# A change to a kernel

A Trainium2 kernel in Tile. Each change is traced through the code before it is run; then its result is given, and at the end why.

## The inputs

From the reference program:

~~~python
D_MODEL = 1024
BATCH = 1
SEQ = 1024
DEPTH = 1
HEAD_DIM = 64
ATTN_HEADS_PER_GROUP = 8
DILATED_GROUPS = ((128, 1), (512, 4), (2048, 16))
N_GROUPS = 3
ATTN_WIDTH = ATTN_HEADS_PER_GROUP * HEAD_DIM
N_ATTN_HEADS = N_GROUPS * ATTN_HEADS_PER_GROUP
QBLOCK = 128
N_BUCKETS = 32
MAX_DISTANCE = 2048
RWKV_HEADS = 8
RWKV_HEAD_SIZE = 64
RWKV_WIDTH = RWKV_HEADS * RWKV_HEAD_SIZE
DECAY_LORA = 64
AAA_LORA = 64
GN_EPS = 64e-5
RMS_EPS = 1e-6
QKV_COLS = 3 * N_GROUPS * ATTN_WIDTH
OFF_ATTN_GATE = QKV_COLS
OFF_RWKV = OFF_ATTN_GATE + ATTN_WIDTH
RWKV_SHIFT_COLS = 3 * RWKV_WIDTH + DECAY_LORA + AAA_LORA
OFF_RWKV_GATE = OFF_RWKV + RWKV_SHIFT_COLS
OFF_MERGE = OFF_RWKV_GATE + RWKV_WIDTH
IN_COLS = OFF_MERGE + 2 * D_MODEL
kernel_name = "hybrid_dilated_attn_rwkv7_gated_merge"
_drawn_inputs = setup_inputs
def setup_inputs(seed: int = 0) -> dict:
    key = jax.random.key(seed)
    ks = jax.random.split(key, 20)
    f32 = jnp.float32
    nrm = lambda k, shape: jax.random.normal(k, shape, f32)
    L = DEPTH
    return {
        "x": nrm(ks[0], (BATCH, SEQ, D_MODEL)),
        "pre_norm_gain": 1.0 + 0.05 * nrm(ks[1], (L, D_MODEL)),
        "w_in": nrm(ks[2], (L, D_MODEL, IN_COLS)) * D_MODEL ** -0.5,
        "rel_bias": 0.5 * nrm(ks[3], (N_BUCKETS, N_ATTN_HEADS)),
        "rwkv_shift_mix": jax.random.uniform(ks[4], (L, RWKV_SHIFT_COLS), f32),
        "rwkv_w0": jax.random.uniform(ks[5], (L, RWKV_WIDTH), f32, -6.0, 1.0),
        "rwkv_w_up": nrm(ks[6], (L, DECAY_LORA, RWKV_WIDTH)) * 0.5 * DECAY_LORA ** -0.5,
        "rwkv_a0": 0.5 * nrm(ks[7], (L, RWKV_WIDTH)),
        "rwkv_a_up": nrm(ks[8], (L, AAA_LORA, RWKV_WIDTH)) * 0.5 * AAA_LORA ** -0.5,
        "rwkv_k_k": 0.85 + 0.05 * nrm(ks[9], (L, RWKV_WIDTH)),
        "rwkv_k_a": 1.0 + 0.05 * nrm(ks[10], (L, RWKV_WIDTH)),
        "rwkv_r_k": 0.1 * nrm(ks[11], (L, RWKV_HEADS, RWKV_HEAD_SIZE)),
        "rwkv_ln_w": 1.0 + 0.05 * nrm(ks[12], (L, RWKV_WIDTH)),
        "rwkv_ln_b": 0.01 * nrm(ks[13], (L, RWKV_WIDTH)),
        "w_up_attn": nrm(ks[14], (L, ATTN_WIDTH, D_MODEL)) * ATTN_WIDTH ** -0.5,
        "w_up_rwkv": nrm(ks[15], (L, RWKV_WIDTH, D_MODEL)) * RWKV_WIDTH ** -0.5,
        "w_out": nrm(ks[16], (L, D_MODEL, D_MODEL)) * D_MODEL ** -0.5,
        "post_norm_gain": 1.0 + 0.05 * nrm(ks[17], (L, D_MODEL)),
    }
def setup_inputs(seed=0):
    import zlib
    import numpy as np
    out = dict(_drawn_inputs(seed))
    spreads = {}
    factors = {'rwkv_w_up': 3.391, 'rwkv_ln_b': 8.0}
    for name, (base, spread) in spreads.items():
        noise = np.random.default_rng([zlib.crc32(name.encode()), seed]).standard_normal(out[name].shape)
        drawn = base * np.exp(spread * noise) if base else spread * noise
        out[name] = __import__('jax').numpy.asarray(drawn.astype(out[name].dtype))
    for name, factor in factors.items():
        out[name] = (out[name] * factor).astype(out[name].dtype)
    return out
~~~

## The kernel

This version passes the check below. Parts that the changes do not touch are left out, as marked.

~~~python
import itertools
import math
from contextlib import ExitStack, nullcontext
import concourse.bass as bass
import concourse.tile as tile
from concourse import mybir
from concourse.masks import make_identity
from concourse._compat import with_exitstack
F32 = mybir.dt.float32
F32R = mybir.dt.float32r
AF = mybir.ActivationFunctionType
ALU = mybir.AluOpType
PSUM = bass.MemoryType.PSUM
DRAM = bass.MemoryType.DRAM
P = 128
S = 1024
D = 1024
KT = 8
HD = 64
NH = 8
NPAIR = 4
AW = 512
RW = 512
OFF_Z = 4608
OFF_R = 5120
OFF_WA = OFF_R + 3 * RW
OFF_ZR = 6784
OFF_GA = 7296
# ... lines 29 to 35 stand in the diff
HALF = 512
OFFS = 6000
ORDER = "prig"
YB = 2
BVB = 3
NFREE = 12
EARLY = 2
FILL = 48 * 13
CPS = SEG // C
KAPPA = math.exp(-0.5)
NEG = -1.0e30
GROUPS = ((128, 1), (512, 4), (2048, 16))
def attention_units():
    units, off = [], 0
    for n in range(8):
        w = 128 if n == 0 else 256
        units.append((0, n, 128 * n + 128 - w, w, off, 256 - w))
        off += w
    for n in range(8):
        w = 128 if n % 2 == 0 else 256
        units.append((1, n, 128 * n + 128 - w, w, off, 512 - w))
        off += w
    for n in range(8):
        units.append((2, n, 128 * n, 128, off, 512))
        off += 128
    return units, off
UNITS, L_COLS = attention_units()
GROUP_COLS = [sum(u[3] for u in UNITS if u[0] == g) for g in range(3)]
GROUP_BASE = [0, GROUP_COLS[0], GROUP_COLS[0] + GROUP_COLS[1]]
def constant_tables():
    import numpy as np
    onehot = np.zeros((32, 3, 384), np.float32)
    fill = np.full((1, 3, 384), NEG, np.float32)
    for g, (window, dil) in enumerate(GROUPS):
        steps = window // dil if g < 2 else 63
        rel = np.arange(steps + 1)
        d = rel * dil
        ratio = np.log(np.maximum(d, 1).astype(np.float32) / 16) / np.float32(math.log(2048 / 16))
        large = np.minimum(16 + (ratio * 16).astype(np.int32), 31)
# ... lines 75 to 89 stand in the diff
        self.hi_on_dve = False
        self.mark = None
    def load_split(self, src, kt, col0):
        nc = self.nc
        out = []
        for k0 in range(0, kt, 4):
            st = self.wst.tile([P, 4, P], F32, name="wstage", tag="wstage")
            nc.sync.dma_start(st, src[k0 * P:(k0 + 4) * P, col0:col0 + P].rearrange("(k p) c -> p k c", p=P))
            hi = self.whl.tile([P, 4, P], F32R, name="whi", tag="whi")
            lo = self.whl.tile([P, 4, P], F32R, name="wlo", tag="wlo")
            self.split(st, hi, lo)
            out += [(hi[:, k], lo[:, k]) for k in range(4)]
        return out
    def split(self, x, hi, lo):
        if self.hi_on_dve:
            self.nc.vector.tensor_copy(hi, x)
        else:
            self.nc.scalar.copy(hi, x)
        self.nc.gpsimd.tensor_tensor(lo, x, hi.bitcast(F32), ALU.subtract)
    def queued(self):
        return self.tc.issue_after(self.mark) if self.mark is not None else nullcontext()
    def proj(self, col0, evac, w=None):
        for _ in self.proj_steps(col0, evac, w):
            pass
    def proj_steps(self, col0, evac, w=None):
        nc = self.nc
        w = w or self.load_split(self.w_in, KT, col0)
        for half in range(2):
            ps = self.acc.tile([P, 512], F32, name="acc", tag="acc")
            hh, hl = self.hT[half]
            for k, (hi, lo) in enumerate(w):
                for j, (wt, x) in enumerate(((hi, hh), (hi, hl), (lo, hh))):
# ... lines 122 to 125 left out
    def span_steps(self, col0, span, evac):
        nc = self.nc
        w = self.load_split(self.w_in, KT, col0)
        ps = self.acc.tile([P, 512], F32, name="acc", tag="acc")
        part = lambda half, lo, k: self.hT[half][lo][:, k].rearrange("p (r i) -> p r i", i=64)[
            :, :, 32 * span:32 * span + 32]
        for k, (hi, lo) in enumerate(w):
            for j, (wt, x) in enumerate(((hi, 0), (hi, 1), (lo, 0))):
                yield
                with self.queued():
                    for half in range(2):
                        nc.tensor.matmul(ps[:, half * 256:half * 256 + 256], wt, part(half, x, k),
                                         start=k == 0 and j == 0 and half == 0, stop=k == KT - 1 and j == 2,
                                         skip_group_check=True)
# ... lines 140 to 154 left out
    def start(self):
# ... lines 156 to 161 left out
        self.acc = pool(name="accp", bufs=3, space=PSUM)
        self.dram = pool(name="dram", bufs=1, space=DRAM)
# ... lines 164 to 167 left out
        self.small = self.sstack.enter_context(tc.tile_pool(name="small", bufs=1))
        self.ident = cst.tile([P, P], F32, name="ident")
        make_identity(nc, self.ident)
# ... lines 171 to 179 left out
        with tc.tile_pool(name="xin", bufs=1) as xin, tc.tile_pool(name="xps", bufs=4, space=PSUM) as xps:
            tiles = []
            def load(t):
# ... lines 183 to 185 left out
                tiles.append(x)
# ... lines 187 to 190 left out
            for half in range(2):
                hh = self.hpool.tile([P, KT, 512], F32R, name=f"hh{half}")
                hl = self.hpool.tile([P, KT, 512], F32R, name=f"hl{half}")
                self.hT.append((hh, hl))
# ... lines 195 to 197 left out
                for j in range(4):
# ... lines 199 to 201 left out
                    sq = xin.tile([P, D], F32, name="sq", tag="sq", bufs=2)
                    st = xin.tile([P, 2], F32, name="st", tag="st", bufs=4)
                    if half:
                        nc.vector.tensor_tensor_reduce(sq, x, x, 1.0, 0.0, ALU.mult, ALU.add, st[:, 0:1])
                    else:
                        nc.scalar.activation(sq, x, AF.Square, accum_out=st[:, 0:1])
                    nc.scalar.activation(st[:, 1:2], st[:, 0:1], AF.Sqrt, bias=self.eps[:, 0:1], scale=1.0 / D)
                    nc.vector.reciprocal(st[:, 0:1], st[:, 1:2])
                    xn = xin.tile([P, D], F32, name="xn", tag="xn", bufs=5)
                    nc.vector.tensor_scalar(xn, x, st[:, 0:1], None, ALU.mult)
                    xs.append(xn)
                for k in range(KT):
                    ps = xps.tile([P, 512], F32, name="xT", tag="xT")
                    for j in range(4):
                        nc.tensor.transpose(ps[:, j * P:(j + 1) * P], xs[j][:, k * P:(k + 1) * P], self.ident)
                    nc.scalar.activation(hh[:, k], ps, AF.Copy, scale=self.gain[:, k:k + 1])
                    nc.vector.scalar_tensor_tensor(hl[:, k], ps, self.gain[:, k:k + 1], hh[:, k].bitcast(F32),
                                                   ALU.mult, ALU.subtract)
    def small_loads(self):
        nc, a = self.nc, self.a
        vecs = self.small.tile([P, 45], F32, name="vecs")
        used = [0]
        def cols(name, n):
            t = vecs[:, used[0]:used[0] + n]
            used[0] += n
            if name is None:
                return t
            src = a[name]
            if len(src.shape) == 3:
                src = src.rearrange("o h n -> o (h n)")
            nc.sync.dma_start(t, src.rearrange("o (k p) -> p (o k)", p=P))
            return t
        self.mix = cols("rwkv_shift_mix", 13)
        self.w0 = cols("rwkv_w0", 4)
        self.a0 = cols("rwkv_a0", 4)
        self.k_k = cols("rwkv_k_k", 4)
        self.k_a = cols("rwkv_k_a", 4)
        self.r_k = cols("rwkv_r_k", 4)
        self.ln_w = cols("rwkv_ln_w", 4)
        self.ln_b = cols("rwkv_ln_b", 4)
        self.k_a1 = cols(None, 4)
# ... lines 243 to 250 stand in the diff
        with tc.tile_pool(name="bs", bufs=1) as bs, tc.tile_pool(name="bps", bufs=2, space=PSUM) as bps:
            oh = bs.tile([32, 1152], F32, name="oh")
            nc.sync.dma_start(oh, a["onehot"])
            rb = bs.tile([32, 24], F32, name="rb")
            nc.sync.dma_start(rb, a["rel_bias"])
            fl = bs.tile([24, 1152], F32, name="fl")
            nc.sync.dma_start(fl, bass.AP(tensor=a["fill"].tensor, offset=a["fill"].offset, ap=[[0, 24], [1, 1152]]))
            bsb = bs.tile([24, 1152], F32, name="bsb")
            self.bias_r = self.dram.tile([24, 384], F32, name="bias_r")
            for g in range(3):
                ps = bps.tile([P, 512], F32, name="pb", tag="pb")
                c = slice(g * 384, g * 384 + 384)
                nc.tensor.matmul(ps[0:24, 0:384], rb, oh[:, c], start=True, stop=True)
                nc.vector.tensor_tensor(bsb[:, c], ps[0:24, 0:384], fl[:, c], ALU.add)
                nc.sync.dma_start(self.bias_r[g * 8:g * 8 + 8], bsb[g * 8:g * 8 + 8, c])
    def bias_rows(self, n):
        self.nc.sync.dma_start(self.bias_d[n], self.bias_r[n:n + 1].to_broadcast([P, 384]))
    def rwkv(self):
        nc, tc, a, cst = self.nc, self.tc, self.a, self.cst
        self.orw_d = self.dram.tile([NPAIR, P, S], F32, name="orw_d")
        self.szr_d = self.dram.tile([NPAIR, P, S], F32, name="szr_d")
        self.ga_d = self.dram.tile([KT, P, S], F32, name="ga_d")
        self.tb_d = self.dram.tile([KT, P, S], F32, name="tb_d")
        with ExitStack() as ctx:
            pool = lambda **k: ctx.enter_context(tc.tile_pool(**k))
            self.rc = rc = pool(name="rc", bufs=1)
            self.rw = pool(name="rw", bufs=1)
            self.ps_ch = pool(name="ps_ch", bufs=1, space=PSUM)
# ... lines 279 to 287 stand in the diff
            self.blk = rc.tile([P, P], F32, name="blk")
            nc.vector.memset(self.blk, 0.0)
            nc.vector.memset(self.blk[0:64, 0:64], 1.0)
            nc.vector.memset(self.blk[64:128, 64:128], 1.0)
            self.hs = rc.tile([P, NPAIR, 2 * NPAIR], F32, name="hs")
            nc.vector.memset(self.hs, 0.0)
            for p in range(NPAIR):
                for h in range(2):
                    nc.vector.memset(self.hs[h * 64:h * 64 + 64, p, 2 * p + h:2 * p + h + 1], 1.0)
            self.selp = rc.tile([2 * NPAIR, NPAIR, P], F32, name="selp")
            ps = self.ps_g.tile([P, NPAIR, SEG], F32, name="pg", tag="pg")
            for p in range(NPAIR):
                nc.tensor.transpose(ps[0:2 * NPAIR, p], self.hs[:, p], self.ident)
            nc.vector.tensor_copy(self.selp, ps[0:2 * NPAIR])
            self.mhalf = rc.tile([P, 1], F32, name="mhalf")
            nc.vector.memset(self.mhalf, -0.5)
            self.smask = rc.tile([P, NPAIR * SEG], F32, name="smask")
            nc.vector.memset(self.smask, 1.0)
# ... lines 306 to 318 stand in the diff
                d = self.t_("q").rearrange("p a t -> p (a t)")
                nc.gpsimd.tensor_tensor(d, raw[:, t0:t0 + 512], raw[:, t0 + 1:t0 + 513], ALU.subtract)
                nc.vector.scalar_tensor_tensor(self.wa[:, t0:t0 + 512], d, self.mix[:, 12:13],
                                               raw[:, t0 + 1:t0 + 513], ALU.mult, ALU.add)
            nc.scalar.activation(self.wa[0:64], self.wa[0:64], AF.Tanh)
            self.raw_d = self.dram.tile([3, NPAIR, P, 1 + S], F32, name="raw_d")
            zero = rc.tile([P, 3 * NPAIR], F32, name="zero")
            nc.vector.memset(zero, 0.0)
            nc.sync.dma_start(self.raw_d.rearrange("i p q t -> q (i p) t")[:, :, 0:1], zero[:, :, None])
            for f in self.span_chunks(0):
                for _ in f:
                    pass
            fill = self.span_chunks(1) + self.z_chunks() + [self.gate(d, 1) for d in range(KT)] + [
                self.gate(d, 0) for d in range(EARLY)]
            free, fill = itertools.chain(*fill[:NFREE]), itertools.chain(*fill[NFREE:])
            segs = []
            for i in range(2):
                segs.append(self.rwkv_inputs(i))
                self.rwkv_gram(segs[i])
            self.rwkv_rows(segs[0])
            for i in range(NSEG):
                with tc.high_priority():
                    steps = self.rwkv_chain(segs[i])
                with tc.high_priority(offset=OFFS):
                    for what in ORDER:
# ... lines 344 to 347 left out
                        if what == "i" and i + 2 < NSEG:
                            segs.append(self.rwkv_inputs(i + 2))
# ... lines 350 to 353 left out
                if i == 0:
                    for _ in free:
                        pass
                for u in range(n := FILL * (i + 1) // NSEG - FILL * i // NSEG):
                    self.mark = steps[u * len(steps) // n]
                    next(fill)
            for _ in fill:
# ... lines 361 to 364 left out
    def gate(self, d, g):
        nc = self.nc
        def evac(half, ps):
            t = self.ev.tile([P, 512], F32, name="tb", tag="zt")
            if g:
                nc.scalar.activation(t, ps, AF.Tanh, scale=0.5)
# ... lines 371 to 374 left out
    def span_chunks(self, span):
        nc = self.nc
        def chunk(p, i):
            def evac(ps):
                t = self.ev.tile([P, HALF], F32, name="rv", tag="zt")
                nc.scalar.copy(t.rearrange("p (i r) -> p r i", r=16), ps.rearrange("p (r i) -> p r i", i=32))
# ... lines 381 to 383 left out
    def by_head(self, q, floor):
        nc = self.nc
        n = 2 * NPAIR
        ps = self.ps_g.tile([P, NPAIR, SEG], F32, name="pg", tag="pg")
        for p in range(NPAIR):
            nc.tensor.matmul(ps[:, 0, 2 * p:2 * p + 2], q[:, p], self.hs[:, p, 2 * p:2 * p + 2], start=True, stop=True)
        rn = self.rw.tile([P, n], F32, name="rn", tag="rn", bufs=2)
        nc.vector.tensor_scalar(rn, ps[:, 0, 0:n], floor, None, ALU.max)
        nc.gpsimd.tensor_tensor(rn, rn, self.mhalf.to_broadcast([P, n]), ALU.pow)
        nc.tensor.transpose(ps[0:n, 1], rn, self.ident)
        rt = self.rw.tile([n, SEG], F32, name="rt", tag="rt")
        nc.vector.tensor_copy(rt, ps[0:n, 1])
        out = self.ps_g.tile([P, NPAIR, SEG], F32, name="pg", tag="pg")
# ... lines 397 to 399 left out
    def z_chunks(self):
        nc = self.nc
        def chunk(hp):
            def evac(half, ps):
                t = self.ev.tile([P, 512], F32, name="zt", tag="zt")
                nc.scalar.activation(t, ps, AF.Tanh, scale=0.5)
                nc.vector.scalar_tensor_tensor(t, t, 1.0, ps, ALU.add, ALU.mult)
# ... lines 407 to 409 left out
    def t_(self, tag, bufs=1):
        return self.rw.tile([P, NPAIR, SEG], F32, name=tag, tag=tag, bufs=bufs)
    def rwkv_inputs(self, s):
        nc = self.nc
        col = lambda t, p: t[:, p:p + 1]
        pairs = range(NPAIR)
        r, k, v = self.t_("r", 2), self.t_("k"), self.t_("v", 2)
        for i, (dst, m0) in enumerate(((r, 0), (k, 4), (v, 8))):
            raw = self.rw.tile([P, NPAIR, 1 + SEG], F32, name="raw", tag="raw", bufs=2)
            nc.sync.dma_start(raw, self.raw_d[i].rearrange("p q t -> q p t")[:, :, s * SEG:s * SEG + SEG + 1])
            d = self.t_("cm")
            nc.gpsimd.tensor_tensor(d, raw[:, :, 0:SEG], raw[:, :, 1:], ALU.subtract)
            for p in pairs:
                nc.vector.scalar_tensor_tensor(dst[:, p], d[:, p], self.mix[:, m0 + p:m0 + p + 1], raw[:, p, 1:],
                                               ALU.mult, ALU.add)
        sig, aa = self.t_("sig"), self.t_("aa")
        for lo, dst, b0 in ((0, sig, self.w0), (64, aa, self.a0)):
            ps = self.ps_g.tile([P, NPAIR, SEG], F32, name="pg", tag="pg")
            for p in pairs:
                nc.tensor.matmul(ps[:, p], self.waup[lo:lo + 64, p * P:(p + 1) * P],
                                 self.wa[lo:lo + 64, s * SEG:(s + 1) * SEG], start=True, stop=True)
            for p in pairs:
                nc.scalar.activation(dst[:, p], ps[:, p], AF.Tanh, bias=col(b0, p), scale=0.5)
        flat = lambda t: t.rearrange("p a t -> p (a t)")
        v4 = lambda t: t.rearrange("p a (c t) -> p a c t", t=C)
        c, cm = self.t_("c"), self.t_("cm")
        nc.vector.tensor_scalar(sig, sig, 1.0, None, ALU.add)
        nc.vector.tensor_tensor_scan(flat(c), self.smask, flat(sig), 0.0, ALU.mult, ALU.add)
        nc.gpsimd.tensor_tensor(cm, c, sig, ALU.subtract)
        q = self.t_("q")
        kk = self.t_("kk")
        for p in pairs:
            nc.scalar.activation(kk[:, p], k[:, p], AF.Copy, scale=col(self.k_k, p))
        nc.scalar.activation(q, kk, AF.Square)
        nc.vector.tensor_tensor(kk, kk, self.by_head(q, 1e-24), ALU.mult)
        ew, ewm, ei = self.t_("q"), cm, self.t_("sig")
        wc = self.rw.tile([P, NPAIR, CPS, 1], F32, name="wc", tag="wc", bufs=2)
        nc.scalar.activation(ew, c, AF.Exp, scale=-0.5 * KAPPA)
        nc.scalar.activation(ewm, cm, AF.Exp, scale=-0.5 * KAPPA)
        nc.scalar.activation(ei, c, AF.Exp, scale=0.5 * KAPPA)
        nc.vector.tensor_copy(wc, v4(ew)[:, :, :, C - 1:C])
        return dict(s=s, r=r, k=k, v=v, kk=kk, aa=aa, ew=ew, ewm=ewm, ei=ei, wc=wc)
    def rwkv_gram(self, sg):
        nc = self.nc
        s, r, k, kk, aa, ew, ewm, ei, wc = (sg[n] for n in ("s", "r", "k", "kk", "aa", "ew", "ewm", "ei", "wc"))
        col = lambda t, p: t[:, p:p + 1]
        pairs = range(NPAIR)
        v4 = lambda t: t.rearrange("p a (c t) -> p a c t", t=C)
        ar = self.rw.tile([P, NPAIR, CPS, 2 * C], F32, name="ar", tag="ar", bufs=3)
        bk = self.rw.tile([P, NPAIR, CPS, 2 * C], F32, name="bk", tag="bk")
        nc.gpsimd.tensor_tensor(ar[:, :, :, 0:C], v4(kk), v4(ewm), ALU.mult)
        nc.gpsimd.tensor_tensor(ar[:, :, :, C:], v4(r), v4(ew), ALU.mult)
        nc.vector.scalar_tensor_tensor(kk, aa, 1.0, kk, ALU.add, ALU.mult)
        nc.vector.scalar_tensor_tensor(bk[:, :, :, 0:C], v4(kk), 0.5, v4(ei), ALU.mult, ALU.mult)
        for p in pairs:
            nc.scalar.activation(aa[:, p], aa[:, p], AF.Identity, bias=col(self.k_a1, p), scale=col(self.k_a, p))
        nc.gpsimd.tensor_tensor(k, k, aa, ALU.mult)
        nc.gpsimd.tensor_tensor(bk[:, :, :, C:], v4(k), v4(ei), ALU.mult)
        bw = []
        for p0 in (0, 2):
            t = self.rw.tile([P, 2, CPS, 2 * C], F32, name="bw", tag=f"bw{p0}")
            nc.gpsimd.tensor_tensor(t, bk[:, p0:p0 + 2], wc[:, p0:p0 + 2].to_broadcast([P, 2, CPS, 2 * C]), ALU.mult)
            bw.append(t)
        for p in pairs:
# ... lines 474 to 534 stand in the diff
        nc.vector.tensor_tensor(bv, ps, v, ALU.mult)
        sg.update(bkt=bkt, uv=uv, bv=bv)
    def rwkv_chain(self, sg):
        nc = self.nc
# ... lines 539 to 579 stand in the diff
    def rwkv_post(self, sg):
        nc = self.nc
        yt = sg["yt"].rearrange("p a h c -> p (a h) c")
        n = 2 * NPAIR
        d = self.t_("d")
        dh = d.rearrange("p a (h c) -> p (a h) c", h=2)
        sm = self.rw.tile([P, n], F32, name="sm", tag="sm", bufs=2)
        nc.vector.tensor_reduce(sm, yt, mybir.AxisListType.X, ALU.add)
        nc.vector.tensor_scalar(sm, sm, -1.0 / HD, None, ALU.mult)
        nc.vector.tensor_tensor(dh, yt, sm[:, :, None].to_broadcast([P, n, HD]), ALU.add)
        nc.scalar.activation(yt, dh, AF.Square)
        nc.vector.tensor_reduce(sm, yt, mybir.AxisListType.X, ALU.add)
        nc.vector.tensor_scalar(sm, sm, 1.0 / HD, GN_EPS, ALU.mult, ALU.add)
        nc.gpsimd.tensor_tensor(sm, sm, self.mhalf.to_broadcast([P, n]), ALU.pow)
        nc.gpsimd.tensor_tensor(dh, dh, sm[:, :, None].to_broadcast([P, n, HD]), ALU.mult)
        ps = self.ps_g.tile([P, NPAIR, SEG], F32, name="pg", tag="pg")
        for p in range(NPAIR):
            nc.tensor.transpose(ps[:, p], d[:, p], self.ident)
        o = self.t_("ys")
        for p in range(NPAIR):
            nc.scalar.activation(o[:, p], ps[:, p], AF.Identity, bias=self.ln_b[:, p:p + 1], scale=self.ln_w[:, p:p + 1])
        nc.gpsimd.tensor_tensor(o, o, sg["bv"], ALU.add)
        t0 = sg["s"] * SEG
        nc.sync.dma_start(self.orw_d.rearrange("k p t -> p k t")[:, :, t0:t0 + SEG], o)
    def up_split(self, pool, k, src, name):
        hi = pool.tile([P, S], F32R, name=f"{name}h{k}", tag=f"{name}h{k}", bufs=1)
        lo = pool.tile([P, S], F32R, name=f"{name}l{k}", tag=f"{name}l{k}", bufs=1)
        self.split(src, hi, lo)
        return hi, lo
    def up(self, w, parts, d, evac):
        nc = self.nc
        w = self.load_split(w, NPAIR, d * P)
        for half in range(2):
            ps = self.acc.tile([P, 512], F32, name="acc", tag="acc")
            c = slice(half * 512, half * 512 + 512)
            for k, ((oh, ol), (hi, lo)) in enumerate(zip(parts, w)):
                nc.tensor.matmul(ps, hi, oh[:, c], start=k == 0, stop=False)
                nc.tensor.matmul(ps, hi, ol[:, c], start=False, stop=False)
                nc.tensor.matmul(ps, lo, oh[:, c], start=False, stop=k == NPAIR - 1)
            evac(half, ps)
    def attention(self):
        nc, tc, a, cst = self.nc, self.tc, self.a, self.cst
        self.oat_d = self.dram.tile([NPAIR, P, S], F32, name="oat_d")
        self.n_md = 0
        self.hi_on_dve = True
        with ExitStack() as ctx:
# ... lines 626 to 628 left out
            self.ae = ae = early.enter_context(tc.tile_pool(name="ae", bufs=1))
            self.ps_w = pool(name="ps_w", bufs=3, space=PSUM)
            self.ps_pv = pool(name="ps_pv", bufs=2, space=PSUM)
            self.bias = []
            for i in range(2):
                b = ae.tile([P, 640], F32, name=f"bias{i}")
                nc.vector.memset(b[:, 512:], NEG)
                self.bias.append(b)
            self.kl = [ae.tile([P, S], F32R, name=f"kl{h}") for h in range(2)]
# ... lines 638 to 643 left out
    def t4(self):
        return self.at.tile([P, S], F32, name="t4", tag="t4", bufs=3)
    def attn_pair(self, hp):
        nc = self.nc
        at = self.at
        for i in range(2):
            b = self.bias[i]
            for g in range(3):
                src = self.bias_d[g * 8 + 2 * hp + i]
                band = lambda off, rows, n: bass.AP(tensor=src.tensor, offset=src.offset + off, ap=[[383, rows], [1, n]])
# ... lines 654 to 658 left out
        st = self.ae.tile([P, 3, 2, 2, 8], F32, name="st", tag="st", bufs=2)
        nums = []
        for g in range(3):
            gi = (g + 2) % 3
            units = [u for u in UNITS if u[0] == g]
            tile = lambda name: self.ae.tile([P, S], F32R, name=name, tag=name)
            qs2, ks2, kl = [tile("q0"), tile("q1")], [tile("k0"), tile("k1")], self.kl
            own = (slice(0, 64), slice(64, 128))
            def queries(half, ps):
                for h in range(2):
                    a, b = own[h], own[1 - h]
                    hi, pv = self.gview(qs2[h][a], g, half), self.pview(ps[a], g)
                    nc.scalar.activation(hi, pv, AF.Copy, scale=0.125)
                    nc.vector.scalar_tensor_tensor(self.gview(qs2[h][b], g, half), pv, 0.125, hi.bitcast(F32),
                                                   ALU.mult, ALU.subtract)
            def keys(half, ps):
                for h in range(2):
                    a, b = own[h], own[1 - h]
                    hi, pv = self.gview(ks2[h][a], g, half), self.pview(ps[a], g)
                    nc.scalar.copy(hi, pv)
                    nc.gpsimd.tensor_copy(self.gview(ks2[h][b], g, half), hi.bitcast(F32))
                    nc.vector.tensor_tensor(self.gview(kl[h][a], g, half), pv, hi.bitcast(F32), ALU.subtract)
# ... lines 681 to 683 left out
            for h in range(2):
                l = self.ae.tile([P, max(GROUP_COLS)], F32, name=f"L{h}", tag=f"L{h}", bufs=2)
                L.append(l)
                for _, n, k0, w, l0, bo in units:
                    l0 -= GROUP_BASE[g]
                    ps = self.ps_w.tile([P, 512], F32, name="pw", tag="pw")
                    qc, kc = slice(128 * n, 128 * n + 128), slice(k0, k0 + w)
                    nc.tensor.matmul(ps[:, :w], qs2[h][:, qc], ks2[h][:, kc], start=True, stop=False)
                    nc.tensor.matmul(ps[:, :w], qs2[h][:, qc], kl[h][:, kc], start=False, stop=True)
                    nc.vector.tensor_tensor_reduce(l[:, l0:l0 + w], ps[:, :w], self.bias[h][:, bo:bo + w],
                                                   1.0, -3.0e38, ALU.add, ALU.max, st[:, gi, 0, h, n:n + 1])
                nm = self.ae.tile([P, 8], F32, name="nm", tag="nm", bufs=2)
                nc.vector.tensor_scalar(nm, st[:, gi, 0, h], -1.0, None, ALU.mult)
                for _, n, k0, w, l0, bo in units:
                    ls = l[:, l0 - GROUP_BASE[g]:l0 - GROUP_BASE[g] + w]
                    nc.scalar.activation(ls, ls, AF.Exp, bias=nm[:, n:n + 1], scale=1.0,
                                         accum_out=st[:, gi, 1, h, n:n + 1])
            if g == 2:
                wd = self.group_weights(st)
# ... lines 703 to 706 left out
            for b in range(2):
                ps = self.ps_w.tile([P, 512], F32, name="pw", tag="pw")
                for j in range(4):
                    nc.tensor.transpose(ps[:, j * P:(j + 1) * P], vt[:, (4 * b + j) * P:(4 * b + j + 1) * P], self.ident)
                p4 = ps.rearrange("p (t h c) -> p t h c", t=4, h=2)
                dh = v[:, 4 * b:4 * b + 4, :, 0:HD]
                nc.scalar.copy(dh, p4)
                nc.vector.tensor_tensor(v[:, 4 * b:4 * b + 4, :, HD:], p4, dh.bitcast(F32), ALU.subtract)
            num = at.tile([P, S], F32, name="num", tag=f"num{g}")
            nums.append(num)
# ... lines 717 to 721 left out
        for g in range(3):
            w = at.tile([P, S], F32, name="wb", tag="wb")
            for h in range(2):
                nc.sync.dma_start(w[h * 64:h * 64 + 64], wd[h, g:g + 1].to_broadcast([64, S]))
            if g == 0:
                r3 = lambda t: t.rearrange("p (r i) -> p r i", r=16)
                nc.vector.tensor_tensor(r3(o), nums[g].rearrange("p (i r) -> p r i", r=16), r3(w), ALU.mult)
                continue
# ... lines 730 to 732 left out
            nc.vector.tensor_tensor(w4, n, w4, ALU.mult)
            nc.vector.tensor_tensor(o, o, w, ALU.add)
        for half in range(2):
            c = slice(half * 512, half * 512 + 512)
            t = at.tile([P, 512], F32, name="tz", tag="wb")
            nc.scalar.activation(t, sz[:, c], AF.Tanh, scale=0.5)
            nc.vector.scalar_tensor_tensor(sz[:, c], t, 1.0, sz[:, c], ALU.add, ALU.mult)
            nc.vector.scalar_tensor_tensor(o[:, c], o[:, c], 0.5, sz[:, c], ALU.mult, ALU.mult)
        nc.sync.dma_start(self.oat_d[hp], o)
    def weighted_values(self, g, h, L, v, num):
        nc, at = self.nc, self.at
        keys = {}
        for _, n, k0, w, l0, bo in (u for u in UNITS if u[0] == g):
            for b in range(w // P):
                keys.setdefault(k0 // P + b, []).append((n, l0 - GROUP_BASE[g] + b * P))
        batches, room = [], 0
        for kb, qs in sorted(keys.items(), key=lambda e: (len(e[1]) < 2, e[0])):
            if room < len(qs):
                batches.append([])
                room = 4
            batches[-1].append((kb, qs))
            room -= len(qs)
        pv = [self.ps_pv.tile([P, 512], F32, name="pv", tag="pv") for _ in range(2)]
        left = [sum(n // 4 == half for qs in keys.values() for n, _ in qs) for half in range(2)]
        fresh = [True, True]
        for batch in batches:
            ps = self.ps_w.tile([P, 512], F32, name="pw", tag="pw")
            blocks = [q for _, qs in batch for q in qs]
            cw = len(blocks) * P
            for j, (n, l0) in enumerate(blocks):
                nc.tensor.transpose(ps[:, j * P:(j + 1) * P], L[:, l0:l0 + P], self.ident)
            ph = at.tile([P, 512], F32R, name="ph", tag="ph", bufs=2)
            pl = at.tile([P, 512], F32R, name="pl", tag="pl", bufs=2)
            nc.scalar.copy(ph[:, :cw], ps[:, :cw])
            nc.vector.tensor_tensor(pl[:, :cw], ps[:, :cw], ph[:, :cw].bitcast(F32), ALU.subtract)
            j = 0
            for kb, qs in batch:
                runs = [qs] if len({n // 4 for n, _ in qs}) == 1 else [[q] for q in qs]
                for run in runs:
                    half, c0, w = run[0][0] // 4, run[0][0] % 4 * P, len(run) * P
                    left[half] -= len(run)
                    cols = slice(j * P, j * P + w)
                    nc.tensor.matmul(pv[half][:, c0:c0 + w], v[:, kb, h], ph[:, cols], start=fresh[half], stop=False,
                                     skip_group_check=True)
                    nc.tensor.matmul(pv[half][0:64, c0:c0 + w], v[:, kb, h, 0:HD], pl[:, cols], start=False,
                                     stop=left[half] == 0, skip_group_check=True)
                    fresh[half] = False
                    j += len(run)
        rows = slice(h * 64, h * 64 + 64)
        for half in range(2):
            c = slice(half * 512, half * 512 + 512)
            nc.scalar.copy(num[rows, c], pv[half][64:128])
            nc.vector.tensor_tensor(num[rows, c], num[rows, c], pv[half][0:64], ALU.add)
    def group_weights(self, st):
        nc, at = self.nc, self.at
        ps = self.ps_w.tile([P, 512], F32, name="pw", tag="pw")
        nc.tensor.transpose(ps[0:96, 0:P], st.rearrange("p g s h n -> p (g s h n)"), self.ident)
# ... lines 790 to 807 left out
        m = at.tile([8, 4, 64], F32, name="gm", tag="gm")
# ... lines 809 to 837 left out
    def finish(self):
        nc, tc, a = self.nc, self.tc, self.a
        with ExitStack() as ctx:
# ... lines 841 to 854 left out
            part = lambda d, half, dt: fin.tile([P, 512], dt, name="ml", tag=f"ml{d}{half}")
            m = [[part(d, half, F32) for half in range(2)] for d in range(KT)]
            pg = fin.tile([P, D], F32, name="pgain")
            src = a["post_norm_gain"]
# ... lines 859 to 866 left out
            with tc.tile_pool(name="oatp", bufs=1, side="right") as op:
# ... lines 868 to 891 left out
            sums = fin.tile([P, 8, 4], F32, name="sums")
            first = fin.tile([P, 8, 512], F32, name="first")
            for half in range(2):
                wh, wl = (w0, w1)[half]
                for t in range(8):
                    st = sums[:, t]
# ... lines 898 to 902 left out
                    sq = quarter("sq")
# ... lines 904 to 920 left out
    def wout_part(self, w, cb, k0):
        hi, lo = w
        st = self.wst.tile([P, 4, P], F32, name="wstage", tag="wstage")
# ... lines 924 to 956 left out
~~~

## The check

Each version is built for the chip and then run in the instruction-level simulator with its race detector on. The run must end, and the outputs must be finite and agree with the reference within bounds. A version can fail by a data race, a semaphore race, a deadlock, NaN or inf, wrong values, a read of memory that it has not written, or a refusal by the build. The simulator fills memory that was never written with NaN and refuses most reads of bytes that still belong to an earlier tile. Tile gives a tile its slot at its first write; tiles of one tag take their slots in the order in which the code first writes them, while other ready work may be reordered; a deadlock over slots is found when the kernel is built. The race detector takes semaphore waits and drains, with what follows from them, as order. Queue order serves between TensorE's matmuls and transposes, except in the row-tile case below; on another engine it does not order a compute instruction's write after an earlier compute instruction's read, whatever the distance. It also counts as data races, when nothing orders them, two engines on one PSUM bank and 32-partition quadrant, reads included; two matmuls from different row tiles of one tiling mode into one bank and quadrant; and two Pool instructions in which different Q7 cores both read or both write the same 16 partitions, the cores being counted from each operand's start partition. A wait on an engine's compute instruction covers its earlier compute instructions. Most reads of SBUF or PSUM bytes last written under another tensor's name are refused, padding included.

## Change 1, to the kernel above

~~~diff
--- before.py
+++ after.py
@@ -29,7 +29,7 @@
 OFF_GB = 8320
 RMS_EPS = 1e-6
 GN_EPS = 64e-5
-C = 32
+C = 64
 NC_ALL = S // C
 SEG = 128
 NSEG = S // SEG
@@ -75,15 +75,21 @@
         bucket = np.where(d < 16, d, large).astype(np.int32)
         onehot[bucket, g, 255 - rel] = 1.0
         fill[0, g, 255 - rel] = 0.0
-    i = np.arange(P)[:, None] % 64
-    t = np.arange(64)[None, :]
-    src, dst = i % 32, t % 32
-    gmask = (np.where(t < 32, src < dst, src <= dst) * np.where(i < 32, -1.0, 1.0)).astype(np.float32)
+    i, t = np.arange(P)[:, None], np.arange(P)[None, :]
+    own, other = i // C == 0, t // C == 0
+    src, dst = i % C, t % C
+    gmask = np.zeros((P, 2, P), np.float32)
+    for h in range(2):
+        b, a = (own, other) if h == 0 else (~own, ~other)
+        gmask[:, h] = np.where(a, src < dst, src <= dst) * np.where(b, -1.0, 1.0)
+    t = np.arange(C)[None, :]
+    lmask = ((src // 32 == t // 32) & (src % 32 >= 16) & (t % 32 < 16)).astype(np.float32)
     sel = np.zeros((2, 4, 4, 2, HD), np.float32)
     for h in range(2):
         for r in range(4):
             sel[h, r, r, h] = 1.0
-    return dict(onehot=onehot.reshape(32, 1152), fill=fill.reshape(1, 1152), gmask=gmask, sel=sel.reshape(8, 512))
+    return dict(onehot=onehot.reshape(32, 1152), fill=fill.reshape(1, 1152), gmask=gmask.reshape(P, 2 * P), lmask=lmask,
+                sel=sel.reshape(8, 512))
 class Kernel:
     def __init__(self, ctx, tc, args):
         self.tc, self.nc, self.ctx, self.a = tc, tc.nc, ctx, args
@@ -243,8 +249,10 @@
         self.waup = self.small.tile([P, RW], F32, name="waup")
         nc.sync.dma_start(self.waup[0:64], a["rwkv_w_up"][0])
         nc.sync.dma_start(self.waup[64:128], a["rwkv_a_up"][0])
-        self.gmask = self.small.tile([P, 64], F32, name="gmask")
-        nc.sync.dma_start(self.gmask, a["gmask"])
+        self.gmask = self.small.tile([P, 2, 2 * C], F32, name="gmask")
+        nc.sync.dma_start(self.gmask.rearrange("p h t -> p (h t)"), a["gmask"])
+        self.lmask = self.small.tile([P, C], F32, name="lmask")
+        nc.sync.dma_start(self.lmask, a["lmask"])
     def bias_table(self):
         nc, tc, a = self.nc, self.tc, self.a
         self.bias_d = [self.dram.tile([P, 384], F32, name=f"bias_d{n}") for n in range(24)]
@@ -279,9 +287,8 @@
             self.ps_y = pool(name="ps_y", bufs=1, space=PSUM)
             self.ps_g = pool(name="ps_g", bufs=3, space=PSUM)
             self.sgn = rc.tile([P, 1], F32, name="sgn")
-            nc.vector.memset(self.sgn, 1.0)
-            nc.vector.memset(self.sgn[0:32], -1.0)
-            nc.vector.memset(self.sgn[64:96], -1.0)
+            nc.vector.memset(self.sgn[0:C], -1.0)
+            nc.vector.memset(self.sgn[C:], 1.0)
             for t in (self.w0, self.a0, self.k_a):
                 nc.vector.tensor_scalar(t, t, 0.5, None, ALU.mult)
             nc.vector.tensor_scalar(self.k_a1, self.k_a, -1.0, 1.0, ALU.mult, ALU.add)
@@ -306,13 +313,18 @@
             nc.vector.memset(self.smask.rearrange("p (c t) -> p c t", t=C)[:, :, 0:1], 0.0)
             self.gt, self.tt = [], []
             for i in range(3):
-                self.gt.append(rc.tile([P, NPAIR, CPS, 2, C], F32, name=f"gt{i}"))
+                self.gt.append(rc.tile([P, 2, NPAIR, CPS, 2 * C], F32, name=f"gt{i}"))
             for i in range(2):
                 self.tt.append(rc.tile([P, NPAIR, CPS, C], F32, name=f"tt{i}"))
+            self.x_d = [self.dram.tile([NH * CPS, C, C], F32, name=f"x_d{i}") for i in range(2)]
+            blank = self.t_("kk").rearrange("p a t -> p (a t)")
+            nc.vector.memset(blank, 0.0)
+            for x_d in self.x_d:
+                nc.sync.dma_start(x_d.rearrange("m (a s) t -> (m a) (s t)", a=P // (NH * CPS)), blank)
             self.st = self.rw.tile([P, NPAIR, HD], F32, name="state", tag="state", bufs=2)
             nc.vector.memset(self.st, 0.0)
             self.wa = rc.tile([P, S], F32, name="wa")
-            raw = self.rw.tile([P, 1 + S], F32, name="waraw", tag="xinv")
+            raw = self.rw.tile([P, 1 + S], F32, name="waraw", tag="bk")
             nc.vector.memset(raw[:, 0:1], 0.0)
             self.proj(OFF_WA, lambda half, ps: nc.scalar.copy(self.nat(raw[:, 1:], half), self.pview(ps, 0)), self.w_wa)
             for t0 in range(0, S, 512):
@@ -474,61 +486,92 @@
             nc.scalar.activation(r[:, p], r[:, p], AF.Copy, scale=col(self.r_k, p))
         nc.gpsimd.tensor_tensor(r, r, k, ALU.mult)
         gt, tt = self.gt[s % 3], self.tt[s % 2]
-        halves = (slice(0, 64), slice(64, 128))
-        nh = NH * CPS
-        tin_d = self.dram.tile([nh, C, C], F32, name=f"tin_d{s}")
-        gm = self.gmask.rearrange("p (b t) -> p b t", t=C)[:, None].to_broadcast([P, 2 * CPS, 2, C])
-        for p0 in (0, 2):
+        own = (slice(0, C), slice(C, 2 * C))
+        for p in pairs:
             ps = self.ps_g.tile([P, 2, CPS, 2 * C], F32, name="pg", tag="pg")
-            for p in range(2):
-                for ch in range(CPS):
-                    for h in halves:
-                        nc.tensor.matmul(ps[h, p, ch], bk[h, p0 + p, ch], ar[h, p0 + p, ch], start=True, stop=True)
-            nc.vector.tensor_tensor(gt[:, p0:p0 + 2].rearrange("p a c b t -> p (a c) b t"),
-                                    ps.rearrange("p a c (b t) -> p (a c) b t", t=C), gm, ALU.mult)
+            for ch in range(CPS):
+                nc.tensor.matmul(ps[:, 0, ch], bk[own[0], p, ch], ar[own[0], p, ch], start=True, stop=True)
+                for i in range(2):
+                    for j in range(2):
+                        nc.tensor.matmul(ps[own[i], 1, ch, own[j]], bk[own[1], p, ch, own[1 - i]],
+                                         ar[own[1], p, ch, own[1 - j]], start=True, stop=True)
+            nc.vector.tensor_tensor(gt[:, :, p], ps, self.gmask[:, :, None].to_broadcast([P, 2, CPS, 2 * C]), ALU.mult)
+        self.rwkv_inverse(s, gt, tt)
+        sg.update(ar=ar, gt=gt, bw=bw, tt=tt)
+    def rwkv_inverse(self, s, gt, tt):
+        nc = self.nc
+        own = (slice(0, C), slice(C, 2 * C))
+        nm, nb = NH * CPS, C // 16
+        each = [(p, ch, h) for p in range(NPAIR) for ch in range(CPS) for h in range(2)]
+        tin_d, x_d = self.dram.tile([nm, C, C], F32, name=f"tin_d{s}"), self.x_d[s % 2]
+        half = lambda d, h: d[h * nm // 2:(h + 1) * nm // 2].rearrange("m s t -> s m t")
+        rows = lambda t, h: t[own[h]].rearrange("q p c t -> q (p c) t")
         for h in range(2):
-            i0 = h * nh // 2
-            nc.sync.dma_start(tin_d[i0:i0 + nh // 2].rearrange("c s t -> s c t"),
-                              gt[h * 64:h * 64 + C, :, :, 0].rearrange("p a c t -> p (a c) t"))
-        x = self.rw.tile([nh, C, C], F32, name="xinv", tag="xinv", bufs=1)
-        nc.sync.dma_start(x, tin_d)
-        tm = self.rw.tile([nh, 240], F32, name="xtmp", tag="xtmp", bufs=1)
-        for j in range(1, C - 1):
-            n = C - 1 - j
+            nc.sync.dma_start(half(tin_d, h), gt[own[h], h, :, :, own[h]].rearrange("q p c t -> q (p c) t"))
+        x = self.rw.tile([nb * nm, 16, 16], F32, name="xinv", tag="ys")
+        block = lambda d, j: d[:, 16 * j:16 * j + 16, 16 * j:16 * j + 16]
+        for j in range(nb):
+            nc.sync.dma_start(x[j * nm:(j + 1) * nm], block(tin_d, j))
+        tm = self.rw.tile([nb * nm, 64], F32, name="xtmp", tag="xtmp", bufs=1)
+        for j in range(1, 15):
+            n = 15 - j
             o = tm[:, :j * n].rearrange("p (m n) -> p m n", n=n)
-            nc.vector.tensor_tensor(o, x[:, 0:j, j:j + 1].to_broadcast([nh, j, n]),
-                                    x[:, j:j + 1, j + 1:].to_broadcast([nh, j, n]), ALU.mult)
+            nc.vector.tensor_tensor(o, x[:, 0:j, j:j + 1].to_broadcast([nb * nm, j, n]),
+                                    x[:, j:j + 1, j + 1:].to_broadcast([nb * nm, j, n]), ALU.mult)
             nc.vector.tensor_tensor(x[:, 0:j, j + 1:], x[:, 0:j, j + 1:], o, ALU.add)
-        nc.vector.memset(x.rearrange("p s t -> p (s t)")[:, 0:C * C:C + 1], 1.0)
-        x_d = self.dram.tile([nh, C, C], F32, name=f"x_d{s}")
-        nc.sync.dma_start(x_d, x)
+        nc.vector.memset(x.rearrange("p s t -> p (s t)")[:, 0:256:17], 1.0)
+        for j in range(nb):
+            nc.sync.dma_start(block(x_d, j), x[j * nm:(j + 1) * nm])
+        sq = lambda name, tag: self.rw.tile([P, NPAIR, CPS, C], F32, name=name, tag=tag)
+        d, dt, qt = sq("xd", "kk"), sq("xt", "aa"), sq("xq", "c")
         for h in range(2):
-            i0 = h * nh // 2
-            nc.sync.dma_start(tt[h * 64:h * 64 + C].rearrange("p a c t -> p (a c) t"),
-                              x_d[i0:i0 + nh // 2].rearrange("c s t -> s c t"))
-        sg.update(ar=ar, gt=gt, bw=bw, tt=tt)
+            nc.sync.dma_start(rows(d, h), half(x_d, h))
+        flat = lambda t: t.rearrange("q p c t -> q (p c t)")
+        nc.vector.transpose(flat(dt), flat(d))
+        psum = lambda: self.ps_g.tile([P, NPAIR, CPS, C], F32, name="pg", tag="pg")
+        ps = psum()
+        for p, ch, h in each:
+            nc.tensor.matmul(ps[own[h], p, ch], gt[own[h], h, p, ch, own[h]], dt[own[h], p, ch], start=True, stop=True)
+        nc.vector.tensor_tensor(qt, ps, self.lmask[:, None, None].to_broadcast([P, NPAIR, CPS, C]), ALU.mult)
+        ps = psum()
+        for p, ch, h in each:
+            nc.tensor.matmul(ps[own[h], p, ch], qt[own[h], p, ch], d[own[h], p, ch], start=True, stop=True)
+        nc.vector.tensor_tensor(tt, ps, d, ALU.add)
+        dt = sq("xt", "aa")
+        nc.vector.transpose(flat(dt), flat(tt))
+        lo, hi = (slice(0, 32), slice(64, 96)), (slice(32, 64), slice(96, 128))
+        ps, qt = psum(), sq("xq", "c")
+        for p, ch, h in each:
+            nc.tensor.matmul(ps[hi[h], p, ch, 0:32], gt[lo[h], h, p, ch, hi[h]], dt[lo[h], p, ch, 0:32], start=True,
+                             stop=True)
+        for h in range(2):
+            nc.scalar.copy(qt[hi[h], :, :, 0:32], ps[hi[h], :, :, 0:32])
+        ps = psum()
+        for p, ch, h in each:
+            nc.tensor.matmul(ps[lo[h], p, ch, 32:64], qt[hi[h], p, ch, 0:32], tt[hi[h], p, ch, 32:64], start=True,
+                             stop=True)
+        for h in range(2):
+            nc.scalar.copy(tt[lo[h], :, :, 32:64], ps[lo[h], :, :, 32:64])
     def rwkv_rows(self, sg):
         nc = self.nc
         r, v, bw = sg["r"], sg["v"], sg["bw"]
         flat = lambda t: t.rearrange("p a t -> p (a t)")
         halves = (slice(0, 64), slice(64, 128))
-        bkt = self.rw.tile([P, NPAIR, CPS, HD], F32, name="bkt", tag="bkt", bufs=2)
-        uv = self.rw.tile([P, NPAIR, CPS, HD], F32, name="uv", tag="uv", bufs=2)
-        for p0 in (0, 2):
-            ps = self.ps_g.tile([P, 2, CPS // 2, 2, HD], F32, name="pg", tag="pg")
-            for p in range(2):
-                for j in range(CPS // 2):
-                    nc.tensor.transpose(ps[:, p, j].rearrange("p h c -> p (h c)"),
-                                        bw[p0 // 2][:, p, 2 * j:2 * j + 2].rearrange("p c t -> p (c t)"), self.ident)
-            for par, rows in enumerate(halves):
-                for h, out in enumerate(halves):
-                    nc.scalar.activation(bkt[out, p0:p0 + 2, par::2], ps[rows, :, :, h], AF.Copy, scale=self.sgn[rows])
+        bkt = self.rw.tile([P, NPAIR, 2, CPS, HD], F32, name="bkt", tag="bkt", bufs=2)
+        uv = self.rw.tile([P, NPAIR, 2, CPS, HD], F32, name="uv", tag="uv", bufs=2)
+        for ch in range(CPS):
+            ps = self.ps_g.tile([P, NPAIR, P], F32, name="pg", tag="pg")
+            for p in range(NPAIR):
+                nc.tensor.transpose(ps[:, p], bw[p // 2][:, p % 2, ch], self.ident)
+            nc.scalar.activation(bkt[:, :, 0, ch], ps[:, :, 0:HD], AF.Copy, scale=self.sgn)
+            nc.scalar.activation(bkt[halves[1], :, 1, ch], ps[halves[0], :, HD:], AF.Copy, scale=-1.0)
+            nc.scalar.copy(bkt[halves[0], :, 1, ch], ps[halves[1], :, HD:])
         ps = self.ps_g.tile([P, NPAIR, SEG], F32, name="pg", tag="pg")
         for p in range(NPAIR):
             nc.tensor.transpose(ps[:, p], v[:, p], self.ident)
         for ch in range(CPS):
             for h in range(2):
-                nc.scalar.copy(uv[64 * h + C:64 * h + 2 * C, :, ch], ps[ch * C:ch * C + C, :, h * HD:h * HD + HD])
+                nc.scalar.copy(uv[halves[1 - h], :, h, ch], ps[halves[ch], :, h * HD:h * HD + HD])
         ps = self.ps_g.tile([P, NPAIR, SEG], F32, name="pg", tag="pg")
         nc.tensor.matmul(flat(ps), self.blk, flat(r), start=True, stop=True)
         bv = self.t_("bv", BVB)
@@ -539,41 +582,47 @@
         ar, gt, bkt, uv, tt, wc = (sg[n] for n in ("ar", "gt", "bkt", "uv", "tt", "wc"))
         yt = self.rw.tile([P, NPAIR, 2, HD], F32, name="yt", tag="yt", bufs=YB)
         sg["yt"] = yt
-        hs = ((slice(0, 64), slice(0, 32), slice(32, 64)), (slice(64, 128), slice(64, 96), slice(96, 128)))
-        each = [(p, *h) for p in range(NPAIR) for h in hs]
+        own = (slice(0, C), slice(C, 2 * C))
+        each = [(p, h, own[h], own[1 - h]) for p in range(NPAIR) for h in range(2)]
         marks = []
         for ch in range(CPS):
             st = self.st
             sw = self.rw.tile([P, NPAIR, HD], F32, name="sw", tag="sw", bufs=1)
             nc.gpsimd.tensor_tensor(sw, st, wc[:, :, ch].to_broadcast([P, NPAIR, HD]), ALU.mult)
-            py = self.ps_y.tile([P, NPAIR, HD], F32, name="rhs", tag="rhs")
+            py = self.ps_y.tile([P, NPAIR, 2, HD], F32, name="rhs", tag="rhs")
             rs = self.rw.tile([P, NPAIR, HD], F32, name="rhs_s", tag="rhs_s", bufs=1)
+            for n, (p, h, u, w) in enumerate(each):
+                nc.tensor.matmul(py[:, p, h], gt[w, h, p, ch], uv[w, p, h, ch], start=n == 0, stop=False,
+                                 skip_group_check=True)
             for p, h, u, w in each:
-                nc.tensor.matmul(py[h, p], gt[w, p, ch].rearrange("p b t -> p (b t)"), uv[w, p, ch], start=p == 0,
-                                 stop=False, skip_group_check=True)
-            for p, h, u, w in each:
-                last = nc.tensor.matmul(py[h, p], ar[h, p, ch], st[h, p], start=False, stop=False,
+                if h == 0:
+                    nc.tensor.matmul(py[:, p, h], ar[u, p, ch], st[u, p], start=False, stop=False,
+                                     skip_group_check=True)
+                    continue
+                last = nc.tensor.matmul(py[u, p, h], ar[u, p, ch, 0:C], st[u, p], start=False, stop=False,
+                                        skip_group_check=True)
+                last = nc.tensor.matmul(py[w, p, h], ar[u, p, ch, C:], st[u, p], start=False, stop=False,
                                         skip_group_check=True)
             marks.append(last.ins)
-            nc.vector.tensor_copy(rs[0:C], py[0:C])
-            nc.scalar.copy(rs[64:64 + C], py[64:64 + C])
+            nc.vector.tensor_copy(rs[own[0]], py[own[0], :, 0])
+            nc.scalar.copy(rs[own[1]], py[own[1], :, 1])
             ps = self.ps_ch.tile([P, NPAIR, HD], F32, name="upd", tag="ch")
             for p, h, u, w in each:
                 last = nc.tensor.matmul(ps[u, p], tt[u, p, ch], rs[u, p], start=True, stop=True)
             marks.append(last.ins)
-            nc.vector.tensor_copy(uv[0:C, :, ch], ps[0:C])
-            nc.scalar.copy(uv[64:64 + C, :, ch], ps[64:64 + C])
+            nc.vector.tensor_copy(uv[own[0], :, 0, ch], ps[own[0]])
+            nc.scalar.copy(uv[own[1], :, 1, ch], ps[own[1]])
             ps = self.ps_ch.tile([P, NPAIR, HD], F32, name="snew", tag="ch")
             for p, h, u, w in each:
-                last = nc.tensor.matmul(ps[h, p], bkt[h, p, ch], uv[h, p, ch], start=True, stop=True)
+                last = nc.tensor.matmul(ps[u, p], bkt[:, p, h, ch], uv[:, p, h, ch], start=True, stop=True)
             marks.append(last.ins)
             sn = self.rw.tile([P, NPAIR, HD], F32, name="state", tag="state", bufs=2)
             nc.vector.tensor_tensor(sn, ps, sw, ALU.add)
             for p, h, u, w in each:
-                last = nc.tensor.matmul(py[w, p], gt[u, p, ch, 1], uv[u, p, ch], start=False, stop=True,
+                last = nc.tensor.matmul(py[w, p, h], gt[u, h, p, ch, w], uv[u, p, h, ch], start=False, stop=True,
                                         skip_group_check=True)
-            for i, (_, _, w) in enumerate(hs):
-                nc.scalar.copy(yt[ch * C:ch * C + C, :, i], py[w])
+            for h in range(2):
+                nc.scalar.copy(yt[ch * C:ch * C + C, :, h], py[own[1 - h], :, h])
             self.st = sn
             marks.append(last.ins)
         return marks
~~~

### Trace

1. Hunks in order.
- `C` 32→64: `CPS` = 128/64 = 2, `NSEG` stays 8.
- Tables: `gmask` becomes [128, 256]; new `lmask` [128, 64].
- `small_loads`: `gmask` tile [P,2,128], new `lmask` tile, two sync DMAs.
- `sgn`: −1 on 0:64, +1 on 64:128.
- Setup: `gt` [P,2,4,2,128] ×3; DRAM `x_d0/1` zeroed from `blank` (tag `kk`); `waraw` moves to tag `bk`.
- `rwkv_gram` tail: one `pg` tile per pair; new `rwkv_inverse` with tags `ys`, `xtmp`, `kk`, `aa`, `c`, four `pg` tiles, two DVE transposes, `tin_d`, `x_d`.
- `rwkv_rows`: `bkt`, `uv` [P,4,2,2,64], new copies out of `pg`.
- `rwkv_chain`: `py` [P,4,2,64] in `ps_y`; new partition ranges for all matmuls.

2. Space. `gt` goes from 4096 to 8192 bytes ×3: +12288. `gmask` +768, `lmask` +256. Tag `xinv` (4100) disappears, `xtmp` 960→256, `bk` 4096→4100. `ar`, `tt`, `bkt`, `uv` keep their sizes; `x` (1024 bytes) fits the 2048 of `ys`. Net about +8.3 KiB. Pools `wst`, `whl`, `ev`, `at` are in left-out lines, so no total can be formed. PSUM: `py` is 4·2·64·4 = 2048 bytes, one bank; gram `ps` 2·2·128·4 = 2048; inverse `ps` 4·2·64·4 = 2048. Bank counts are unchanged. The lines passing `lmask` into `a` are left out.

3. `x_d` zeroing: `a = 128 // 16 = 8`, s = 8, so (m a) = 128 rows of (s t) = 512 floats, equal to `blank` [128, 512]. Later only diagonal 16×16 blocks are rewritten, so the whole-matrix read `half(x_d, h)` finds every byte written under the name `x_d`.

4. Slots with one buffer: can a cycle form? Tag `kk`: `blank`, `kk`(0), `xd`(0), `kk`(1). `xd` is first written after the last read of `kk`, `scalar_tensor_tensor(bk[..0:C], v4(kk), ...)`, which precedes the gram matmuls. `aa` is last read by `tensor_tensor(k, k, aa)`, `c` by `activation(ei, c, ...)`; both precede `xt`, `xq`. The second `xt` follows the first inverse matmuls, the second `xq` the second ones. Tag `ys`: `x`(0), `x`(1), `x`(2), then by `ORDER = "prig"` `o`(0), `x`(3), `o`(1); `o`(i) needs chain i, which needs `tt`(i). `waraw` is consumed before the first `bk`. The dispatch of p, r, g is left out. The printed lines give no cycle.

5. Gram matmuls, pair p, all in one bank. Head 0: `matmul(ps[:, 0, ch], bk[0:64, p, ch], ar[0:64, p, ch])`, K=64 at row 0, M=128. Head 1: `ps[own[i], 1, ch, own[j]]` from `bk[64:128, ..., own[1-i]]`, K=64 at row 64, M=64. Two row tiles share bank and quadrants, but the shapes are 64×128 against 64×64; the check counts only pairs of one tiling mode. The four head-1 matmuls share row tile 64. All 512 columns on 128 partitions are written before `tensor_tensor(gt[:, :, p], ps, gmask...)`, which has one PSUM input. This place is possible, not certain.

6. Layout of `gt`: head 0 rows b (0:64), k (64:128), columns a, r. Head 1: i=1 takes `own[0]` of `bk`, so b sits on 64:128, and a on columns 64:128; `gmask` uses `~own, ~other` to match. `gt[own[h], h, :, :, own[h]]` is the b·a block; strides 256 and 128 merge into (p c) = 8 = nm/2.

7. Inverse. nm = 16, nb = 4, `x` [64,16,16], all loaded by four DMAs. `tm` needs j·n: j=1 14, j=7 56, j=14 14, all ≤ 64. `0:256:17` gives 16 diagonal entries. The Trainium skill, "VectorE: DVE Perf Modes", states that the DVE transpose works in 32×32 blocks; `d` is zero outside diagonal 16-blocks, so `dt` is its transpose, and the second `dt` is read only at `[lo[h], ..., 0:32]`, a diagonal block. Matmuls one and two: row `own[h]` into `ps[own[h]]`, so the two row tiles hit quadrants 0-1 and 2-3. Third: rows 0 / 64 into partitions 32:64 / 96:128. Fourth: rows 32 / 96 into 0:32 / 64:96. Each quadrant sees a single row tile. `qt[hi[h], ..., 0:32]` is copied before it is read, and `tensor_tensor(tt, ps, d)` writes the whole of `tt`.

8. Rows. `bw[p//2][:, p%2, ch]` is [128,128]; its transpose puts b on 0:64, k on 64:128, heads along columns. Head 0 keeps that with `sgn`; head 1 is swapped with scale −1 on b. `uv[halves[1-h], :, h, ch]` gets v; `uv[own[h], :, h, ch]` gets u in the chain before `matmul(ps[u, p], bkt[:, p, h, ch], uv[:, p, h, ch])`. All reads are covered.

9. Chain, accumulation. `start=n == 0` on `py[:, 0, 0]` writes 128 partitions. The Trainium skill, "PSUM — Partial Sum Buffer", states that such a matmul clears the written-bits of the bank on the quadrants it writes, and that later ones overwrite where the bit is clear. The other seven use disjoint columns (p·128 + h·64), so they overwrite; the later loops add. The flags are sound.

10. Chain, row tiles in `py`, segment 0, ch=0, first loop `matmul(py[:, p, h], gt[w, h, p, ch], uv[w, p, h, ch])`:
- n=0: p=0, h=0, w=64:128: K=64 at row 64, M=128, columns 0:64, quadrants 0-3.
- n=1: p=0, h=1, w=0:64: K=64 at row 0, M=128, columns 64:128, quadrants 0-3.
- n=4: p=2, h=0, row 64, columns 256:320.
- n=7: p=3, h=1, row 0, columns 448:512.
All eight are 64×128, alternate between row tiles 64 and 0, and write one bank on all four quadrants. Does any wait order them? Their inputs are `gt` (DVE, in gram) and the v half of `uv` (ScalarE, in rows); neither producer depends on a matmul of this loop, so a wait on them covers no earlier one. The columns are disjoint, so no data dependency links n=0 to n=1, and the first reader, `tensor_copy(rs[own[0]], py[own[0], :, 0])`, comes after both loops. What remains is queue order, which the check does not accept across row tiles. The same PSUM page states that different row tiles may not write one bank at once and that software has to synchronise them. The old loop wrote `py[h, p]`, rows 32 into partitions 0:64 and rows 96 into 64:128, which kept the row tiles in separate quadrants; that separation is gone. The second loop adds the pair again: h=0 `matmul(py[:, p, 0], ar[0:64], st[0:64])` is 64×128 at row 0 over columns written from row 64. This is a bank conflict on every schedule.

11. Rest of the chain. `upd`: rows u into `ps[u]`, separate quadrants. `snew`: K=128, one row tile. The last loop (64×64) puts row 0 into 64:128 and row 64 into 0:64; against the earlier 64×64 writes it is ordered through the `rs` → `upd` → `uv` waits. `yt[ch·64:+64, :, h]` is filled for ch 0, 1 and both heads.

12. Weighing. A build refusal for the 8.3 KiB of SBUF would come first, but is only possible. The gram pair of step 5 is possible and of the same kind. The conflict of step 10 is certain, met at the first chunk of segment 0, before any output is compared. The forecast is a data race on the `py` bank.

Verdict before the run: it fails with a data race (chance of passing: 6 in 100).

### Result

The version failed with a data race.

~~~text
PsumBankConflict: PSUM bank conflict (core 0): PE WRITE(rhs_1862) and the earlier PE WRITE(rhs_1862) both use PSUM bank 4, partitions 0-31, and nothing orders them: the earlier instruction is PE instruction #1535 and engine PE is only synchronized with PE instructions through #1525. PSUM collision: two Tensor Engine matmuls from different row tiles (stationary operands at SBUF partitions 64 and 0, tiling mode 64x128) write the same PSUM bank quadrant (partitions 0-127 and 0-127) without ordering. The PE array runs different row tiles of one tiling mode concurrently; on trn2 this is NRT error 1004 (PSUM_COLLISION) at 4 or more fp32 columns per matmul and silently wrong sums at 1-2 columns.
Prior Instruction I-1864 :  PE Matmult out=[dt.float32@rhs_1862_set:[[512, 128], [1, 64]]] in=[dt.float32@uv_1829_set+65536:[[1024, 64], [1, 64]], dt.float32@gt0_427_set+131072:[[2048, 64], [1, 128]]] start_tensor_calc=True stop_tensor_calc=False tile_size=(64, 128) tile_position=(64, 0) 
Current Instruction I-1865 :  PE Matmult out=[dt.float32@rhs_1862_set+64:[[512, 128], [1, 64]]] in=[dt.float32@uv_1829_set+128:[[1024, 64], [1, 64]], dt.float32@gt0_427_set+1024:[[2048, 64], [1, 128]]] start_tensor_calc=False stop_tensor_calc=False tile_size=(64, 128) tile_position=(0, 0) 
~~~

## Trying a fix

Step 10 found it: I-1864 and I-1865 are its n=0 and n=1, `gt[w, h, p, ch]` at rows 64 and 0, mode 64x128, columns 0 and 64 of `rhs_1862`. The loop needs one row tile; K=128 supplies it once the other half of `uv` is zero.

~~~diff
--- before.py
+++ after.py
@@ -560,4 +560,6 @@
         bkt = self.rw.tile([P, NPAIR, 2, CPS, HD], F32, name="bkt", tag="bkt", bufs=2)
         uv = self.rw.tile([P, NPAIR, 2, CPS, HD], F32, name="uv", tag="uv", bufs=2)
+        for h in range(2):
+            nc.vector.memset(uv[halves[h], :, h], 0.0)
         for ch in range(CPS):
             ps = self.ps_g.tile([P, NPAIR, P], F32, name="pg", tag="pg")
@@ -593,5 +595,5 @@
             rs = self.rw.tile([P, NPAIR, HD], F32, name="rhs_s", tag="rhs_s", bufs=1)
             for n, (p, h, u, w) in enumerate(each):
-                nc.tensor.matmul(py[:, p, h], gt[w, h, p, ch], uv[w, p, h, ch], start=n == 0, stop=False,
+                nc.tensor.matmul(py[:, p, h], gt[:, h, p, ch], uv[:, p, h, ch], start=n == 0, stop=False,
                                  skip_group_check=True)
             for p, h, u, w in each:
~~~

All eight first matmuls become K=128, one row tile; the zero half adds nothing, and each chunk's u overwrites only its own `ch` later. The `ar` loop keeps 64x128 at row 0 beside 64x64 at row 64, two modes, as in the gram. The last loop's 64x64 writes follow the `uv` waits. No space is added. What remains is risk from code not yet run: later segments, the inverse's values, and rounding at `C` = 64. Chance of passing: 75 in 100.

The patched version passed the check.

The run confirms that the two edited places suffice for the check; the patched version was not run on a chip. The patch cures the fault: the opening loop has one row tile, and the b rows of each head's `gt` meet zeros in `uv`. It adds two memsets per segment. The second loop and the gram still mix 64x128 and 64x64 in one bank, which the check allows; the passing run does not show what a chip does with that mix.

## Why change 1 failed

The rule comes from the message and from the Trainium skill, "PSUM — Partial Sum Buffer": row tiles of one tiling mode that differ may not write one bank and quadrant at once, and software must order them. Before the change, `py[h, p]` kept the heads in separate quadrants. A chip would be harmed: at 64 columns per matmul, message and skill page both give error 1004.

The trace in hindsight. The forecast before the first run was right, and step 10 decided it. The passing run settles the space doubt of step 2 and the slot doubt of step 4, both resting on left-out lines. The gram pair of step 5 (64×128 against 64×64 in one bank) was not reported and stands unchanged in the patched version, which passed. The second-loop conflict of step 10 lay past the reported pair; in the patched version the columns it adds to were written with K=128, so it is gone without an edit there. The values of steps 6 to 8 were first compared in the patched version and agreed within bounds.

To carry over. When a change widens matmul outputs or merges heads into one PSUM tile, list for each matmul its operand start partition, tile size, bank and output quadrants. Two of one tile size from different start partitions into one bank and quadrant need a cure such as separate PSUM tiles or quadrants, a wait or an explicit drain, or one full-height matmul over zeroed rows; disjoint columns and queue order do not serve.
